# A change to a kernel

A Trainium2 kernel in Tile for eight cores. Each change is traced through the code before it is run; then its result is given, and at the end why.

## The inputs

From the reference program:

~~~python
D_MODEL = 2048
BATCH = 1
SEQ = 256
DEPTH = 2
HEAD_DIM = 128
ROPE_THETA = 10000.0
GRID_W = 64
BLOCK = 128
EPS = 1e-6
NEG_INF = -1e30
A_HEADS = 4
A_KV = 2
A_WINDOW = 128
B_HEADS = 4
B_KV = 4
B_PATTERNS = ((128, 1), (512, 4), (2048, 16))
C_HEADS = 4
C_KV = 2
D_HEADS = 4
D_KV = 4
NA_ROWS = 8
NA_COLS = 16
MIXER_HEADS = ((A_HEADS, A_KV), (B_HEADS, B_KV), (C_HEADS, C_KV), (D_HEADS, D_KV))
N_BRANCH = 4
BRANCH_W = A_HEADS * HEAD_DIM
IN_COLS = sum((2 * h + 2 * kv) * HEAD_DIM for h, kv in MIXER_HEADS)
kernel_name = "hybrid_gated_parallel_mixers_encoder"
_drawn_inputs = setup_float32
def setup_float32(seed: int = 0) -> dict:
    key = jax.random.key(0)
    ks = jax.random.split(key, 14)
    nrm = jax.random.normal
    f32 = jnp.float32
    return {
        "x": nrm(ks[0], (BATCH, SEQ, D_MODEL), f32),
        "c": nrm(ks[1], (BATCH, D_MODEL), f32),
        "norm_g": 1.0 + 0.02 * nrm(ks[2], (DEPTH, D_MODEL), f32),
        "w_ada": nrm(ks[3], (DEPTH, D_MODEL, 3 * D_MODEL), f32) * D_MODEL ** -0.5,
        "b_ada": 0.01 * nrm(ks[4], (DEPTH, 3 * D_MODEL), f32),
        "w_in": nrm(ks[5], (DEPTH, D_MODEL, IN_COLS), f32) * D_MODEL ** -0.5,
        "a_sink": nrm(ks[6], (DEPTH, A_HEADS), f32),
        "c_q_norm": 1.0 + 0.02 * nrm(ks[7], (DEPTH, HEAD_DIM), f32),
        "c_k_norm": 1.0 + 0.02 * nrm(ks[8], (DEPTH, HEAD_DIM), f32),
        "d_rel_bias": 0.1 * nrm(ks[9], (DEPTH, D_HEADS, 2 * NA_ROWS - 1, 2 * NA_COLS - 1), f32),
        "w_gate_merge": nrm(ks[10], (DEPTH, D_MODEL, N_BRANCH * D_MODEL), f32) * D_MODEL ** -0.5,
        "w_branch": nrm(ks[11], (DEPTH, N_BRANCH, BRANCH_W, D_MODEL), f32) * BRANCH_W ** -0.5,
        "w_out": nrm(ks[12], (DEPTH, D_MODEL, D_MODEL), f32) * D_MODEL ** -0.5,
        "final_g": 1.0 + 0.02 * nrm(ks[13], (D_MODEL,), f32),
    }
def setup_float32(seed=0):
    import zlib
    import numpy as np
    out = dict(_drawn_inputs(seed))
    spreads = {}
    factors = {'norm_g': 4.406,
     'b_ada': 4.149,
     'a_sink': 8.0,
     'c_q_norm': 8.0,
     'c_k_norm': 8.0,
     'd_rel_bias': 5.105,
     'final_g': 2.791}
    for name, (base, spread) in spreads.items():
        noise = np.random.default_rng([zlib.crc32(name.encode()), seed]).standard_normal(out[name].shape)
        drawn = base * np.exp(spread * noise) if base else spread * noise
        out[name] = __import__('jax').numpy.asarray(drawn.astype(out[name].dtype))
    for name, factor in factors.items():
        out[name] = (out[name] * factor).astype(out[name].dtype)
    return out
def setup_inputs():
    return {k: jnp.asarray(v).astype(jnp.bfloat16) for k, v in setup_float32(0).items()}
~~~

## The kernel

This version passes the check below. Parts that the changes do not touch are left out, as marked.

~~~python
import numpy as np
import ml_dtypes
from concourse import mybir
import concourse.bass as bass
BF = mybir.dt.bfloat16
F32 = mybir.dt.float32
H = mybir.dt.float16
FR = mybir.dt.float32r
AF = mybir.ActivationFunctionType
OP = mybir.AluOpType
AX = mybir.AxisListType
EPS = 1e-6
NEG = -1e30
D = 2048
T = 256
KT = 16
NW = 20
PACE = 4
def input_shard_spec():
    return {
        "w_out": (None, None, ("core_a", "core_b", "hbm")),
        "w_branch": (None, None, None, ("core_a", "core_b", "hbm")),
    }
def _rope(pos, dim):
    inv = 10000.0 ** (-np.arange(0, dim, 2, dtype=np.float32) / dim)
    ang = pos.astype(np.float32)[:, None] * inv[None, :]
    ang = np.concatenate([ang, ang], axis=-1)
    return np.cos(ang).T, np.sin(ang).T
def _rot(dim):
    h = dim // 2
    m = np.zeros((dim, dim), np.float32)
    for o in range(h):
        m[o + h, o] = -1.0
        m[o, o + h] = 1.0
    return m
def _constants():
    pos = np.arange(T)
    c1, s1 = _rope(pos, 128)
    cr, sr = _rope(pos // 64, 64)
    cc, sc = _rope(pos % 64, 64)
# ... lines 41 to 43 left out
    one, zero = np.ones((128, T), np.float32), np.zeros((128, T), np.float32)
    cos = [c1, c1, np.concatenate([cr, cc]), one]
    sin = [s1, s1, np.concatenate([sr, sc]), zero]
    rot = [_rot(128), _rot(128), r64, np.zeros((128, 128), np.float32)]
    q, k = pos[:, None], pos[None, :]
    band = np.where(np.abs(q - k) <= 128, 0.0, NEG)
    cnt = (np.abs(q - k) <= 64).astype(int) + ((q - k) % 4 == 0) + ((q - k) % 16 == 0)
    dil = np.where(cnt > 0, np.log(np.maximum(cnt, 1)), NEG)
    cs = np.clip(q % 64 - 8, 0, 48)
    na = np.where((k % 64 >= cs) & (k % 64 < cs + 16), 0.0, NEG)
    bias = [band, dil, np.zeros((T, T)), na]
    bf = np.zeros((4, 128, 2 * T + 128 + 2 * T), np.float32)
    for n in range(4):
        bf[n, :, 0:256] = cos[n]
        bf[n, :, 256:512] = sin[n]
        bf[n, :, 512:640] = rot[n]
        bf[n, :, 640:896] = bias[n][:128]
        bf[n, :, 896:1152] = bias[n][128:]
    fl = np.zeros((4, 128, 8), np.float32)
    for n in range(4):
        fl[n, :, 0] = n == 2
        fl[n, :, 1] = n != 2
        fl[n, :, 2] = (n == 2) / 128.0
        fl[n, :, 3] = EPS if n == 2 else 1.0
        fl[n, :, 4] = n == 3
        fl[n, :, 5] = n == 0
        fl[n, :, 6] = 0.0 if n == 0 else NEG
        fl[n, :, 7] = EPS
    return bf, fl
def kernel(tc, ins, outs):
    nc = tc.nc
    ins = {k: v[tuple(slice(None) for _ in v.shape)] for k, v in ins.items()}
    cbf, cfl = _constants()
    d_cbf = nc.inline_tensor(cbf, name="k_cbf")
    d_cfl = nc.inline_tensor(cfl, name="k_cfl")
    d_id = nc.inline_tensor(np.eye(128).astype(ml_dtypes.bfloat16), name="k_id")
    d_idf = nc.inline_tensor(np.eye(128).astype(np.float32), name="k_idf")
    d_scr = nc.dram_tensor("d_scr", [64, 4, 576], BF)
    def ids(eng):
        p = eng.partition_id()
        n = (p >> 1).with_bounds(min_val=0, max_val=3)
        s = p & 1
        return p, n, s
    sp, sn, ss = ids(nc.sync)
    ap_, an, as_ = ids(nc.scalar)
    vp, vn, vs = ids(nc.vector)
    gp, gn, gs = ids(nc.gpsimd)
    def sel(n, s, hl):
        bd = n & 1
        if hl == 0:
            return (1 - bd) * s
        return 1 - (1 - bd) * (1 - s)
    with tc.sbuf_pool(name="sb", bufs=1) as pool, \
            tc.sbuf_pool(name="wp", bufs=NW) as wpool, \
            tc.sbuf_pool(name="wk", bufs=1) as wk, \
            tc.sbuf_pool(name="wk4", bufs=4) as wk4, \
            tc.psum_pool(name="pa", bufs=4) as pa, \
            tc.psum_pool(name="pb", bufs=4) as pb:
        def mk(shape, dt, name, tag=None):
            return pool.tile(shape, dt, tag=tag or name, name=name)
        def psa(name):
            return pa.tile([128, 512], F32, tag="a", name=name)
        def psb(name, dt=F32):
            return pb.tile([128, 512 if dt == F32 else 1024], dt, tag="b", name=name)
        hist = []
        def paced(inst):
            if len(hist) >= PACE:
                tc.add_manual_dep(inst.ins, hist[-PACE].ins.name,
                                  mybir.DependencyInfo(mybir.DependencyClass.Sync, mybir.DependencyReason.DATA),
                                  reason="pace")
            hist.append(inst)
        W = {}
        queue = []
        dmas = {}
        def sync_dep(frm, to, why):
            tc.add_manual_dep(frm.ins, to.ins.name,
                              mybir.DependencyInfo(mybir.DependencyClass.Sync, mybir.DependencyReason.DATA), reason=why)
        def hold(key, hf, inst):
            sync_dep(dmas[key, hf], inst, "hold")
        def want(key, src):
            queue.append((key, src, 0))
            queue.append((key, src, 1))
        def want2(k1, s1, k2, s2):
            for hf in range(2):
                queue.append((k1, s1, hf))
                queue.append((k2, s2, hf))
        def feed(n):
            for _ in range(n):
                if not queue:
                    return
                key, src, hf = queue.pop(0)
                t = wpool.tile([128, 8, 256], BF, tag="w", name=f"w_{key}{hf}")
                for q in range(2):
                    k0 = hf * 8 + q * 4
                    i = nc.sync.dma_start(out=t[:, q * 4:q * 4 + 4],
                                          in_=src.rearrange("(k p) c -> p k c", p=128)[:, k0:k0 + 4])
                    paced(i)
                    dmas.setdefault((key, hf), i)
                W[key, hf] = t
        def wt(key, k, lo=0, hi=256):
            return W[key, k // 8][:, k % 8, lo:hi]
        base = sn * 1536 + (sn >> 1) * 512
        bd = sn & 1
# ... lines 147 to 153 left out
        def w_ada(l, ch):
            return ins["w_ada"][l][:, bass.ds(sp * 256 + ch * D, 256)]
        def w_in(l, c):
            return ins["w_in"][l][:, bass.ds(off[c], 256)]
        def w_gate(l, n):
            return ins["w_gate_merge"][l][:, bass.ds(sp * 256 + n * D, 256)]
        want("ada01", w_ada(0, 1))
        want("ada00", w_ada(0, 0))
        for l in range(2):
            want2(f"q{l}", w_in(l, "q"), f"k{l}", w_in(l, "k"))
            want(f"v{l}", w_in(l, "v"))
            want(f"g{l}", w_in(l, "g"))
            for n in range(4):
                want(f"g{l}{n}", w_gate(l, n))
            want(f"br{l}", ins["w_branch"][l].rearrange("n w c -> (n w) c"))
            want(f"ada{l}2", w_ada(l, 2))
            if l == 0:
                want("ada11", w_ada(1, 1))
            want(f"o{l}", ins["w_out"][l])
            if l == 0:
                want("ada10", w_ada(1, 0))
        ident = mk([128, 128], BF, "ident")
        nc.scalar.dma_start(out=ident[:], in_=d_id[:])
        crow = mk([20, 128], BF, "crow")
        nc.sync.dma_start(out=crow[0:16, :], in_=ins["c"].rearrange("o (k p) -> (o k) p", p=128))
        nc.scalar.dma_start(out=crow[16:18, :], in_=ins["c_q_norm"])
        nc.scalar.dma_start(out=crow[18:20, :], in_=ins["c_k_norm"])
        xt = mk([128, 2, D], BF, "xt")
        for t in range(2):
            paced(nc.sync.dma_start(out=xt[:, t, :], in_=ins["x"][0, t * 128:(t + 1) * 128, :]))
        feed(8)
        wsb = mk([4, 576], BF, "wsb")
        nc.vector.memset(wsb[:], 0.0)
        brow = mk([128, 128], BF, "brow")
        nc.scalar.dma_start(out=brow[0:96, :], in_=ins["b_ada"].rearrange("l (k p) -> (l k) p", p=128))
        nc.scalar.dma_start(out=brow[96:128, :], in_=ins["norm_g"].rearrange("l (k p) -> (l k) p", p=128))
        flg = mk([128, 8], F32, "flg")
        nc.gpsimd.dma_start(out=flg[:], in_=d_cfl[bass.ds(gn, 1)].rearrange("o p f -> (o p) f"))
        wdst = wsb[:, 64:512].rearrange("a (i c) -> a i c", c=64)[:, :, 17:48]
        for l in range(2):
            nc.gpsimd.dma_start(out=wdst[2 * l:2 * l + 2],
                                in_=ins["d_rel_bias"][l][bass.ds(gs * 2, 2), 4:11, :])
        cst = mk([128, 1152], F32, "cst")
        d_c = d_cbf[bass.ds(sn, 1)].rearrange("o p f -> (o p) f")
        paced(nc.sync.dma_start(out=cst[:, 0:640], in_=d_c[:, 0:640]))
        feed(4)
        paced(nc.sync.dma_start(out=cst[:, 640:1152], in_=d_c[:, 640:1152]))
        feed(8)
        xo = mk([128, 2, 256], BF, "xo")
        ones = mk([128, 128], BF, "ones")
        nc.vector.memset(ones[:], 1.0)
        onesf = mk([128, 128], F32, "onesf")
        nc.vector.memset(onesf[:], 1.0)
        identf = mk([128, 128], F32, "identf")
        nc.gpsimd.tensor_copy(identf[:], ident[:])
        onesr = mk([128, 128], FR, "onesr")
        nc.vector.tensor_copy(onesr[:], onesf[:])
        ccol = mk([128, 20], F32, "ccol")
        th = mk([128, 16], F32, "th")
        cond = mk([128, 16], H, "cond")
        bcol = mk([128, 2, 3, 2], F32, "bcol")
        gcol = mk([128, 2, 2], F32, "gcol")
        def cond_setup():
            ps = psb("ps_c", BF)
            nc.tensor.transpose(ps[:, 0:20], crow[:, :], ident[0:20, 0:20])
            nc.vector.tensor_copy(ccol[:], ps[:, 0:20])
            nc.scalar.activation(th[:], ccol[:, 0:16], AF.Tanh, scale=0.5)
            nc.scalar.preload_act_table_set("natural_log_exp_and_others")
            nc.vector.tensor_scalar(th[:], th[:], 1.0, 0.5, OP.add, OP.mult)
            nc.vector.tensor_tensor(cond[:], th[:], ccol[:, 0:16], OP.mult)
        def bias_setup():
            ps = psb("ps_b", BF)
            nc.tensor.transpose(ps[:, 0:128], brow[:], ident[:])
            nc.vector.tensor_copy(bcol[:].rearrange("p l c m -> p (l c) m"),
                                  ps[:, 0:96].rearrange("p (l r m) -> p l r m", l=6, m=2)[:, :, bass.ds(vp, 1), :]
                                  .rearrange("p l r m -> p l (r m)"))
            nc.vector.tensor_copy(gcol[:], ps[:, 96:128].rearrange("p (l r m) -> p l r m", l=2, m=2)
                                  [:, :, bass.ds(vp, 1), :].rearrange("p l r m -> p l (r m)"))
        def ada(l, ch):
            p = psb(f"ps_ada{l}{ch}")
            o = mk([128, 2], F32, f"ada{l}{ch}")
            for m in range(2):
                for k in range(KT):
                    nc.tensor.matmul(p[:, m:m + 1], lhsT=wt(f"ada{l}{ch}", k, m * 128, (m + 1) * 128), rhs=cond[:, k:k + 1],
                                     start=(k == 0), stop=(k == KT - 1))
            nc.vector.tensor_tensor(o[:], p[:, 0:2], bcol[:, l, ch, :], OP.add)
            return o
        ag_as = mk([128, 8, 4], F32, "ag_as")
        ag_s1 = mk([128, 8, 2], F32, "ag_s1")
        ag_y = mk([128, 8, 512], H, "ag_y")
        ag_m = [mk([128, 8, 256], H, f"ag_m{i}") for i in range(2)]
        ag_x = [mk([128, 8, 256], H, f"ag_x{i}") for i in range(2)]
        ag_q = [mk([8, 128], F32, f"ag_q{i}") for i in range(2)]
        ag_oq = [mk([128, 8, 1 + i], F32, f"ag_oq{i}") for i in range(2)]
        ag_of = [mk([128, 8, 256 if i == 0 else 128], H, f"ag_of{i}") for i in range(3)]
        allb = [ag_as, ag_s1, ag_y, *ag_m, *ag_x, *ag_q, *ag_oq, *ag_of]
        eng = {mybir.EngineType.PE, mybir.EngineType.Activation, mybir.EngineType.DVE, mybir.EngineType.Pool}
        with tc.collective(replica_groups=[list(range(8))], shared_outs=[b[:] for b in allb], sems=18) as cc, \
                tc.manual_schedule(engines=eng):
            cond_setup()
            nsem = [0]
            def gather(dst, src, pat="R p f -> S p R f"):
                i = nsem[0]
                nsem[0] += 1
                inc = cc.remote_dma_broadcast_einops(dst[:], src, remote_sem=cc.sems[i], repeat=pat)
                def wait():
                    cc.wait_inc(cc.sems[i], inc, acquire=[dst[:]])
                return wait
            ssq = mk([128, 2], F32, "ssq")
            hT = mk([128, KT, 256], H, "hT0")
            jv = hT[:].rearrange("p (a k) t -> p a (k t)", a=2)
            nc.scalar.activation(jv[:, 0, :], xt[:, 0, :], AF.Square, accum_out=ssq[:, 0:1])
            nc.scalar.activation(jv[:, 1, :], xt[:, 1, :], AF.Square, accum_out=ssq[:, 1:2])
            rst = mk([128, 2], F32, "rst")
            xT = mk([128, KT, 256], BF, "xT", tag="xT")
            for g in range(8):
                ps = psb(f"ps_t{g}", BF)
                for j in range(2):
                    for t in range(2):
                        k = g * 2 + j
                        nc.tensor.transpose(ps[:, j * 256 + t * 128:j * 256 + t * 128 + 128],
                                            xt[:, t, k * 128:(k + 1) * 128], ident[:])
                nc.vector.tensor_copy(xT[:, 2 * g:2 * g + 2, :].rearrange("p k t -> p (k t)"), ps[:, 0:512])
            bias_setup()
            nc.scalar.activation(rst[:], ssq[:], AF.Ln, scale=1.0 / D, bias=flg[:, 7:8])
            nc.scalar.activation(rst[:], rst[:], AF.Exp, scale=-0.5)
            asend = mk([128, 4], F32, "asend")
            o = ada(0, 1)
            nc.vector.scalar_tensor_tensor(asend[:, 0:2], o[:], 1.0, gcol[:, 0, :], OP.add, OP.mult)
            o = ada(0, 0)
            ia = nc.vector.tensor_copy(asend[:, 2:4], o[:])
            hold("q0", 1, ia)
            wt_as = gather(ag_as, asend[:])
            dg = mk([128, 2, 128], F32, "dg")
            psR0 = psb("psR0")
            for t in range(2):
                nc.vector.tensor_scalar(dg[:, t, :], identf[:], rst[:, t:t + 1], None, OP.mult)
                nc.tensor.matmul(psR0[:, t * 128:(t + 1) * 128], lhsT=onesf[:], rhs=dg[:, t, :], start=True, stop=True)
            R0 = mk([128, 256], F32, "R0")
            nc.vector.tensor_copy(R0[:], psR0[:, 0:256])
            rotm = mk([128, 128], FR, "rotm")
            identr = mk([128, 128], FR, "identr")
            nc.gpsimd.tensor_copy(identr[:], identf[:])
            identh = mk([128, 128], H, "identh")
            nc.gpsimd.tensor_copy(identh[:], ident[:])
            nc.gpsimd.dma_start(out=d_scr[:].rearrange("c a w -> a c w"),
                                in_=wsb[:].rearrange("a (o w) -> a o w", o=1).broadcast_to([4, 64, 576]))
            shr = mk([128, 4, 448], BF, "shr")
            for rr in range(2):
                nc.gpsimd.dma_start(out=shr[rr * 64:rr * 64 + 64],
                                    in_=bass.AP(tensor=d_scr[:].tensor, offset=64 + 32 - 64 * rr,
                                                ap=[[4 * 576 - 1, 64], [576, 4], [1, 448]]))
            snk = mk([128, 8], BF, "snk")
            nc.gpsimd.dma_start(out=snk[:], in_=ins["a_sink"].rearrange("l h -> (l h)").partition_broadcast(128))
            for t in range(2):
                nc.gpsimd.dma_start(out=xo[:, t, :], in_=ins["x"][0, t * 128:(t + 1) * 128, bass.ds(gp * 256, 256)])
            fgb = mk([128, 256], BF, "fgb")
            nc.gpsimd.dma_start(out=fgb[:], in_=ins["final_g"][bass.ds(gp * 256, 256)].partition_broadcast(128))
            feed(4)
            warm = psb("warm")
            for i in range(4):
                nc.tensor.matmul(warm[:], lhsT=ident[:], rhs=xT[:, 2 * i:2 * i + 2, :].rearrange("p k t -> p (k t)"),
                                 start=True, stop=True)
            wt_as()
            for k in range(KT):
                hx = wk4.tile([128, 256], F32, tag="hx", name=f"hx0{k}")
                a, b = ag_as[:, k // 2, k % 2:k % 2 + 1], ag_as[:, k // 2, 2 + k % 2:3 + k % 2]
                nc.vector.scalar_tensor_tensor(hx[:], xT[:, k, :], a, R0[:], OP.mult, OP.mult)
                if k % 3 == 2:
                    nc.vector.tensor_scalar(hT[:, k, :], hx[:], b, None, OP.add)
                else:
                    nc.scalar.activation(hT[:, k, :], hx[:], AF.Identity, bias=b)
            gc = mk([128, 4], F32, "gc")
            nc.vector.tensor_scalar(gc[:], ccol[:, 16:20], flg[:, 0:1], flg[:, 1:2], OP.mult, OP.add)
            nc.vector.tensor_scalar(gc[:, 0:2], gc[:, 0:2], 128.0 ** -0.5, None, OP.mult)
            def tables(l):
                d = {}
                for j, c in ((0, "q"), (2, "k")):
                    for i, f in enumerate("cs"):
                        d[f + c] = mk([128, 256], F32, f"t{f}{c}{l}", tag=f"t{f}{c}")
                        nc.vector.tensor_scalar(d[f + c][:], cst[:, i * 256:i * 256 + 256], gc[:, j + l:j + l + 1],
                                                None, OP.mult)
                return d
            td = tables(0)
            nc.vector.tensor_copy(rotm[:], cst[:, 512:640])
            snf = mk([128, 8], F32, "snf")
            nc.gpsimd.tensor_scalar(snf[:], snk[:], flg[:, 5:6], flg[:, 6:7], OP.mult, OP.add)
            snk2 = mk([128, 2, 2], F32, "snk2")
            nc.gpsimd.tensor_copy(snk2[:], snf[:].rearrange("p (l s h) -> p l s h", l=2, s=2)[:, :, bass.ds(gs, 1), :]
                                  .rearrange("p l s h -> p l (s h)"))
            btile = mk([128, 4, 2, 256], FR, "btile")
            def bias_tiles(l):
                for qt in range(2):
                    lo = 192 if qt == 0 else 64
                    for hl in range(2):
                        nc.vector.scalar_tensor_tensor(
                            btile[:, 2 * l + hl, qt, :], shr[:, 2 * l + hl, lo:lo + 256], flg[:, 4:5],
                            cst[:, 640 + qt * 256:896 + qt * 256], OP.mult, OP.add)
            xres = mk([128, 2, 256], F32, "xres")
            def own_x():
                ps = psb("ps_xo", BF)
                for m in range(2):
                    for t in range(2):
                        nc.tensor.transpose(ps[:, m * 256 + t * 128:m * 256 + t * 128 + 128],
                                            xo[:, t, m * 128:(m + 1) * 128], ident[:])
                nc.vector.tensor_copy(xres[:].rearrange("p m t -> p (m t)"), ps[:, 0:512])
            def bc(t):
                return t[:].rearrange("p (o t) -> p o t", o=1).broadcast_to([128, 2, 256])
            S = [dict(), dict()]
            def qk_proj(l, lo, hi):
                st = S[l]
                if lo == 0:
                    st["q"], st["k"] = psa(f"psq{l}"), psa(f"psk{l}")
                for k in range(KT):
                    for c in "qk":
                        for m in range(2):
                            nc.tensor.matmul(st[c][:, m * 256 + lo:m * 256 + hi],
                                             lhsT=wt(f"{c}{l}", k, m * 128, (m + 1) * 128),
                                             rhs=st["h"][:, k, lo:hi], start=(k == 0 and m == 0),
                                             stop=(k == KT - 1 and m == 1))
            def v_proj(l, t):
                st = S[l]
                if t == 0:
                    st["v"] = psb(f"psv{l}")
                for k in range(KT):
                    nc.tensor.matmul(st["v"][:, t * 256:(t + 1) * 256], lhsT=st["h"][:, k, t * 128:(t + 1) * 128],
                                     rhs=wt(f"v{l}", k), start=(k == 0), stop=(k == KT - 1))
            def g_proj(l, lo, hi):
                st = S[l]
                if lo == 0:
                    st["g"] = psa(f"psg{l}")
                for m in range(2):
                    for k in range(KT):
                        nc.tensor.matmul(st["g"][:, m * 256 + lo:m * 256 + hi],
                                         lhsT=wt(f"g{l}", k, m * 128, (m + 1) * 128),
                                         rhs=st["h"][:, k, lo:hi], start=(k == 0), stop=(k == KT - 1))
            def rope_in(l):
                st = S[l]
                psq, psk = st["q"], st["k"]
                sq = st["sq"] = wk.tile([128, 2, 512], FR, tag="sq", name=f"sq{l}")
                nc.scalar.activation(sq[:, 0, :], psq[:], AF.Square)
                nc.scalar.activation(sq[:, 1, :], psk[:], AF.Square)
                cqk = mk([128, 4, 512], FR, f"cqk{l}", tag="xt")
                cq, ck = st["c"] = cqk[:, 0:2, :], cqk[:, 2:4, :]
                q3 = psq[:].rearrange("p (h t) -> p h t", h=2)
                k3 = psk[:].rearrange("p (h t) -> p h t", h=2)
                for j, c in enumerate("cs"):
                    nc.vector.tensor_tensor(cq[:, j, :].rearrange("p (h t) -> p h t", h=2), q3,
                                            bc(td[l][c + "q"]), OP.mult)
                for j, c in enumerate("cs"):
                    for hl in range(2):
                        nc.vector.tensor_tensor(ck[:, j, hl * 256:(hl + 1) * 256].rearrange("p (o t) -> p o t", o=1),
                                                k3[:, bass.ds(sel(vn, vs, hl), 1), :],
                                                td[l][c + "k"][:].rearrange("p (o t) -> p o t", o=1), OP.mult)
            def rope(l):
                st = S[l]
                sq = st["sq"]
                vsb = st["vsb"] = wk.tile([128, 2, 2, 128], H, tag="v", name=f"v{l}")
                v4 = st["v"][:].rearrange("p (t h d) -> p t h d", t=2, h=2)
                for hl in range(2):
                    nc.scalar.activation(vsb[:, :, hl:hl + 1, :], v4[:, :, bass.ds(sel(an, as_, hl), 1), :], AF.Copy)
                ps_n = [psb(f"psn{l}{j}") for j in range(2)]
                F = wk.tile([128, 2, 512], F32, tag="F", name=f"F{l}")
                for j in range(2):
                    nc.tensor.matmul(ps_n[j][:], lhsT=onesr[:], rhs=sq[:, j, :], start=True, stop=True)
                ps_r = [psb(f"psr{l}{j}") for j in range(2)]
                for j, c in enumerate(st["c"]):
                    nc.tensor.matmul(ps_r[j][:], lhsT=identr[:], rhs=c[:, 0, :], start=True, stop=False)
                    nc.tensor.matmul(ps_r[j][:], lhsT=rotm[:], rhs=c[:, 1, :], start=False, stop=True)
                for j in range(2):
                    nc.scalar.activation(F[:, j, :], ps_n[j][:], AF.Ln, scale=flg[:, 2:3], bias=flg[:, 3:4])
                nc.scalar.activation(F[:].rearrange("p j t -> p (j t)"), F[:].rearrange("p j t -> p (j t)"),
                                     AF.Exp, scale=-0.5)
                qk = st["qk"] = wk.tile([128, 2, 512], FR, tag="sq", name=f"qk{l}")
                nc.vector.tensor_tensor(qk[:, 0, :], ps_r[0][:], F[:, 0, :], OP.mult)
                for hl in range(2):
                    nc.vector.tensor_tensor(
                        qk[:, 1, hl * 256:(hl + 1) * 256].rearrange("p (o t) -> p o t", o=1),
                        ps_r[1][:, hl * 256:(hl + 1) * 256].rearrange("p (o t) -> p o t", o=1),
                        F[:, 1, :].rearrange("p (h t) -> p h t", h=2)[:, bass.ds(sel(vn, vs, hl), 1), :], OP.mult)
            def scores(l):
                st = S[l]
                qk = st["qk"]
                ps_s = [psb(f"pss{l}{j}") for j in range(2)]
                for hl in range(2):
                    for qt in range(2):
                        nc.tensor.matmul(ps_s[hl][:, qt * 256:(qt + 1) * 256],
                                         lhsT=qk[:, 0, hl * 256 + qt * 128:hl * 256 + qt * 128 + 128],
                                         rhs=qk[:, 1, hl * 256:(hl + 1) * 256], start=True, stop=False)
                        nc.tensor.matmul(ps_s[hl][:, qt * 256:(qt + 1) * 256], lhsT=identr[:],
                                         rhs=btile[:, l * 2 + hl, qt, :], start=False, stop=True)
                mx = wk.tile([128, 2, 2], F32, tag="mx", name=f"mx{l}")
                se = wk.tile([128, 2, 2], F32, tag="se", name=f"se{l}")
                den = wk.tile([128, 2, 2], F32, tag="den", name=f"den{l}")
                P = st["P"] = wk.tile([128, 2, 512], H, tag="P", name=f"P{l}")
                for hl in range(2):
                    nc.vector.tensor_reduce(mx[:, hl, :], ps_s[hl][:].rearrange("p (a k) -> p a k", a=2), AX.X, OP.max)
                    nc.vector.tensor_scalar(mx[:, hl, :], mx[:, hl, :], snk2[:, l, hl:hl + 1], -1.0, OP.max, OP.mult)
                for hl in range(2):
                    for qt in range(2):
                        nc.scalar.activation(P[:, hl, qt * 256:(qt + 1) * 256], ps_s[hl][:, qt * 256:(qt + 1) * 256],
                                             AF.Exp, bias=mx[:, hl, qt:qt + 1], accum_out=den[:, hl, qt:qt + 1])
                    nc.scalar.activation(se[:, hl, :], mx[:, hl, :], AF.Exp, bias=snk2[:, l, hl:hl + 1])
                for hl in range(2):
                    nc.vector.tensor_tensor(den[:, hl, :], den[:, hl, :], se[:, hl, :], OP.add)
                    nc.vector.reciprocal(den[:, hl, :], den[:, hl, :])
                    for qt in range(2):
                        nc.vector.tensor_scalar(P[:, hl, qt * 256:(qt + 1) * 256], P[:, hl, qt * 256:(qt + 1) * 256],
                                                den[:, hl, qt:qt + 1], None, OP.mult)
                tg = wk.tile([128, 512], F32, tag="tg", name=f"tg{l}")
                nc.scalar.activation(tg[:], st["g"][:], AF.Tanh, scale=0.5)
                u = st["u"] = wk.tile([128, 512], F32, tag="u", name=f"u{l}")
                nc.vector.scalar_tensor_tensor(u[:], tg[:], 1.0, st["g"][:], OP.add, OP.mult)
            def gates(l, hf, n, ms=(0, 1), act=True):
                st = S[l]
                pr = n // 2
                if n % 2 == 0 and 0 in ms:
                    st["pz", hf, pr] = psa(f"pz{l}{hf}{pr}")
                p = st["pz", hf, pr]
                for m in ms:
                    c = (n % 2) * 256 + m * 128
                    for k in range(KT):
                        nc.tensor.matmul(p[:, c:c + 128], lhsT=wt(f"g{l}{n}", k, m * 128, (m + 1) * 128),
                                         rhs=st["h"][:, k, hf * 128:(hf + 1) * 128], start=(k == 0), stop=(k == KT - 1))
                if n % 2 and 1 in ms and act:
                    gate_act(l, hf, pr)
            def gate_act(l, hf, pr):
                st = S[l]
                if True:
                    p = st["pz", hf, pr]
                    z = st["zt", hf, pr] = wk.tile([128, 512], H, tag=f"zt{hf}{pr}", name=f"zt{l}{hf}{pr}")
                    nc.scalar.activation(z[:], p[:], AF.Tanh, scale=0.5)
            def p_transpose(l):
                st = S[l]
                pt = st["pt"] = wk.tile([128, 2, 512], H, tag="pt", name=f"pt{l}")
                for hl in range(2):
                    pp = psb(f"pp{l}{hl}", H)
                    for kt in range(2):
                        for qt in range(2):
                            nc.tensor.transpose(pp[:, kt * 256 + qt * 128:kt * 256 + qt * 128 + 128],
                                                st["P"][:, hl, qt * 256 + kt * 128:qt * 256 + kt * 128 + 128], identh[:])
                    nc.vector.tensor_copy(pt[:, hl, :], pp[:, 0:512])
            def attend(l):
                st = S[l]
                psy = psb(f"psy{l}")
                for hl in range(2):
                    for kt in range(2):
                        nc.tensor.matmul(psy[:, hl * 256:(hl + 1) * 256], lhsT=st["vsb"][:, kt, hl, :],
                                         rhs=st["pt"][:, hl, kt * 256:(kt + 1) * 256], start=(kt == 0), stop=(kt == 1))
                ysb = wk.tile([128, 512], H, tag="ysb", name=f"ysb{l}")
                nc.vector.scalar_tensor_tensor(ysb[:], psy[:], 0.25, st["u"][:], OP.mult, OP.mult)
                st["wy"] = gather(ag_y, ysb[:])
            y2 = ag_y[:].rearrange("p r (h t) -> p (r h) t", h=2)
            m2 = [t[:].rearrange("p r (h t) -> p (r h) t", h=2) for t in ag_m]
            def branch(l, hf, hook=None):
                st = S[l]
                if hf == 0:
                    st["wy"]()
                msb = wk.tile([128, 256], H, tag=f"msb{hf}", name=f"msb{l}{hf}")
                acc = wk.tile([128, 256], H, tag="acc", name=f"acc{l}{hf}")
                for n in range(4):
                    pj = psa(f"pj{l}{hf}{n}")
                    for m in range(2):
                        c = m * 128
                        for j in range(4):
                            k = n * 4 + j
                            nc.tensor.matmul(pj[:, c:c + 128], lhsT=wt(f"br{l}", k, m * 128, (m + 1) * 128),
                                             rhs=y2[:, k, hf * 128:(hf + 1) * 128], start=(j == 0), stop=(j == 3))
                    c = (n % 2) * 256
                    o = acc if n == 0 else wk4.tile([128, 512], H, tag="hx", name=f"mt{l}{hf}{n}")[:, 0:256]
                    nc.vector.scalar_tensor_tensor(o if n else o[:], st["zt", hf, n // 2][:, c:c + 256], 1.0, pj[:, 0:256],
                                                   OP.add, OP.mult)
                    if n:
                        nc.vector.tensor_tensor((msb if n == 3 else acc)[:], acc[:], o, OP.add)
                    if hook:
                        hook(n)
                st["wm", hf] = gather(ag_m[hf], msb[:])
            xsend = mk([128, 2, 2, 128], H, "xsend")
            sqx = mk([128, 2, 2, 128], BF, "sqx")
            qs = mk([1, 2, 128], F32, "qs")
            Rb = mk([128, 2, 128], F32, "Rb")
            wx = {}
            def out0(hf, gate, a1):
                st = S[0]
                st["wm", hf]()
                pso = psa(f"pso0{hf}")
                for m in range(2):
                    for k in range(KT):
                        nc.tensor.matmul(pso[:, m * 128:(m + 1) * 128], lhsT=wt("o0", k, m * 128, (m + 1) * 128),
                                         rhs=m2[hf][:, k, :], start=(k == 0), stop=(k == KT - 1))
                for m in range(2):
                    xr = xres[:, m, hf * 128:(hf + 1) * 128]
                    nc.vector.scalar_tensor_tensor(xr, pso[:, m * 128:(m + 1) * 128], gate[:, m:m + 1],
                                                   xr, OP.mult, OP.add)
                    nc.scalar.activation(sqx[:, hf, m, :], xr, AF.Square)
                    nc.vector.tensor_scalar(xsend[:, hf, m, :], xr, a1[:, m:m + 1], None, OP.mult)
                wx["x", hf] = gather(ag_x[hf], xsend[:, hf].rearrange("p m t -> p (m t)"))
            def out0_ssq(hf):
                psqx = psb(f"psqx{hf}")
                for m in range(2):
                    nc.tensor.matmul(psqx[0:1, 0:128], lhsT=ones[:, 0:1], rhs=sqx[:, hf, m, :],
                                     start=(m == 0), stop=(m == 1))
                i = nc.vector.tensor_copy(qs[:, hf, :], psqx[0:1, 0:128])
                wx["q", hf] = gather(ag_q[hf], qs[:, hf, :], "R p f -> S (R p) f")
                return i
            def h1_rstd(hf):
                wx["q", hf]()
                psR = psb(f"psR{hf}")
                nc.tensor.matmul(psR[:, 0:128], lhsT=onesf[0:8, :], rhs=ag_q[hf][:], start=True, stop=True)
                nc.scalar.activation(Rb[:, hf, :], psR[:, 0:128], AF.Ln, scale=1.0 / D, bias=flg[:, 7:8])
                nc.scalar.activation(Rb[:, hf, :], Rb[:, hf, :], AF.Exp, scale=-0.5)
            def h1(hf, gr):
                st = S[1]
                x2 = ag_x[hf][:].rearrange("p r (h t) -> p (r h) t", h=2)
                for g in gr:
                    if g == 0:
                        wx["x", hf]()
                    hx = wk4.tile([128, 2, 128], F32, tag="hx", name=f"hx1{hf}{g}")
                    nc.vector.tensor_tensor(hx[:], x2[:, 2 * g:2 * g + 2, :],
                                            Rb[:, hf:hf + 1, :].broadcast_to([128, 2, 128]), OP.mult)
                    if g % 2:
                        nc.vector.tensor_scalar(st["h"][:, 2 * g, hf * 128:(hf + 1) * 128], hx[:, 0, :],
                                                ag_s1[:, g, 0:1], None, OP.add)
                    else:
                        nc.scalar.activation(st["h"][:, 2 * g, hf * 128:(hf + 1) * 128], hx[:, 0, :],
                                             AF.Identity, bias=ag_s1[:, g, 0:1])
                    nc.scalar.activation(st["h"][:, 2 * g + 1, hf * 128:(hf + 1) * 128], hx[:, 1, :],
                                         AF.Identity, bias=ag_s1[:, g, 1:2])
            S[0]["h"] = hT
            td = [td]
            qk_proj(0, 0, 256)
            feed(4)
            rope_in(0)
            bias_tiles(0)
            v_proj(0, 0)
            v_proj(0, 1)
            feed(2)
            rope(0)
            g_proj(0, 0, 256)
            feed(2)
            scores(0)
            gates(0, 0, 0)
            gates(0, 0, 1)
            p_transpose(0)
            gates(0, 0, 2)
            attend(0)
            gates(0, 0, 3)
            td.append(tables(1))
            own_x()
            gates(0, 1, 0)
            feed(2)
            gates(0, 1, 1)
            bias_tiles(1)
            branch(0, 0)
            gate0 = ada(0, 2)
            gates(0, 1, 2)
            a1 = mk([128, 2], F32, "a1")
            o = ada(1, 1)
            nc.vector.scalar_tensor_tensor(a1[:], o[:], 1.0, gcol[:, 1, :], OP.add, OP.mult)
            feed(8)
            out0(0, gate0, a1)
            gates(0, 1, 3, (0,))
            i = out0_ssq(0)
            hold("k1", 1, i)
            gates(0, 1, 3, (1,))
            nc.scalar.preload_act_table_set("natural_log_exp_and_others")
            feed(2)
            s1 = ada(1, 0)
            wt_s1 = gather(ag_s1, s1[:])
            feed(2)
            S[1]["h"] = mk([128, KT, 256], H, "hT1", tag="xT")
            def hook(n):
                if n == 1:
                    h1_rstd(0)
                    wt_s1()
                if n == 2:
                    h1(0, (0,))
            branch(0, 1, hook)
            feed(2)
            h1(0, range(1, 8))
            qk_proj(1, 0, 128)
            out0(1, gate0, a1)
            feed(2)
            v_proj(1, 0)
            i = out0_ssq(1)
            feed(2)
            hold("g11", 1, i)
            g_proj(1, 0, 128)
            h1_rstd(1)
            gates(1, 0, 0)
            h1(1, range(8))
            qk_proj(1, 128, 256)
            feed(4)
            rope_in(1)
            v_proj(1, 1)
            feed(2)
            g_proj(1, 128, 256)
            feed(2)
            rope(1)
            gates(1, 0, 1, act=False)
            scores(1)
            gate_act(1, 0, 0)
            gates(1, 0, 2)
            gates(1, 0, 3)
            p_transpose(1)
            gates(1, 1, 0)
            attend(1)
            gates(1, 1, 1)
            gates(1, 1, 2)
            branch(1, 0)
            gates(1, 1, 3)
            nc.scalar.preload_act_table_set("natural_log_exp_and_others")
            branch(1, 1)
            gate1 = ada(1, 2)
            gT = mk([128, 2, 128], F32, "gT", tag="dg")
            psgr = psb("psgr")
            psxt = psb("psxt")
            xtok = mk([128, 2, 256], F32, "xtok")
            gR = mk([128, 256], F32, "gR")
            for m in range(2):
                for t in range(2):
                    nc.tensor.transpose(psxt[:, t * 256 + m * 128:t * 256 + m * 128 + 128],
                                        xres[:, m, t * 128:(t + 1) * 128], identf[:])
            for m in range(2):
                nc.vector.tensor_scalar(gT[:, m, :], onesf[:], gate1[:, m:m + 1], None, OP.mult)
                nc.tensor.matmul(psgr[:, m * 128:(m + 1) * 128], lhsT=gT[:, m, :], rhs=identf[:],
                                 start=True, stop=True)
            nc.vector.tensor_copy(xtok[:].rearrange("p t c -> p (t c)"), psxt[:])
# ... lines 682 to 684 left out
            xf = mk([128, 2, 256], F32, "xf")
            jq = mk([128, 256], BF, "jq")
            wt_o, wt_oq = [], []
            sm = mk([128, 2], F32, "sm")
# ... lines 689 to 731 left out
~~~

## The check

Each version is built for the chip and then run in the instruction-level simulator with its race detector on. The run must end, and the outputs must be finite and agree with the reference within bounds. A version can fail by a data race, a semaphore race, a deadlock, NaN or inf, wrong values, a read of memory that it has not written, or a refusal by the build. The simulator fills memory that was never written with NaN and refuses most reads of bytes that still belong to an earlier tile. Tile gives a tile its slot at its first write; tiles of one tag take their slots in the order in which the code first writes them, while other ready work may be reordered; a deadlock over slots is found when the kernel is built. The race detector takes semaphore waits and drains, with what follows from them, as order. Queue order serves between TensorE's matmuls and transposes, except in the row-tile case below; on another engine it does not order a compute instruction's write after an earlier compute instruction's read, whatever the distance. It also counts as data races, when nothing orders them, two engines on one PSUM bank and 32-partition quadrant, reads included; two matmuls from different row tiles of one tiling mode into one bank and quadrant; and two Pool instructions in which different Q7 cores both read or both write the same 16 partitions, the cores being counted from each operand's start partition. A wait on an engine's compute instruction covers its earlier compute instructions. Most reads of SBUF or PSUM bytes last written under another tensor's name are refused, padding included.

## Change 1, to the kernel above

~~~diff
--- before.py
+++ after.py
@@ -78,7 +78,6 @@
     d_cfl = nc.inline_tensor(cfl, name="k_cfl")
     d_id = nc.inline_tensor(np.eye(128).astype(ml_dtypes.bfloat16), name="k_id")
     d_idf = nc.inline_tensor(np.eye(128).astype(np.float32), name="k_idf")
-    d_scr = nc.dram_tensor("d_scr", [64, 4, 576], BF)
     def ids(eng):
         p = eng.partition_id()
         n = (p >> 1).with_bounds(min_val=0, max_val=3)
@@ -167,10 +166,9 @@
                 want(f"g{l}{n}", w_gate(l, n))
             want(f"br{l}", ins["w_branch"][l].rearrange("n w c -> (n w) c"))
             want(f"ada{l}2", w_ada(l, 2))
+            want(f"o{l}", ins["w_out"][l])
             if l == 0:
                 want("ada11", w_ada(1, 1))
-            want(f"o{l}", ins["w_out"][l])
-            if l == 0:
                 want("ada10", w_ada(1, 0))
         ident = mk([128, 128], BF, "ident")
         nc.scalar.dma_start(out=ident[:], in_=d_id[:])
@@ -199,7 +197,6 @@
         feed(4)
         paced(nc.sync.dma_start(out=cst[:, 640:1152], in_=d_c[:, 640:1152]))
         feed(8)
-        xo = mk([128, 2, 256], BF, "xo")
         ones = mk([128, 128], BF, "ones")
         nc.vector.memset(ones[:], 1.0)
         onesf = mk([128, 128], F32, "onesf")
@@ -239,7 +236,7 @@
             nc.vector.tensor_tensor(o[:], p[:, 0:2], bcol[:, l, ch, :], OP.add)
             return o
         ag_as = mk([128, 8, 4], F32, "ag_as")
-        ag_s1 = mk([128, 8, 2], F32, "ag_s1")
+        ag_s1 = mk([128, 8, 4], F32, "ag_s1")
         ag_y = mk([128, 8, 512], H, "ag_y")
         ag_m = [mk([128, 8, 256], H, f"ag_m{i}") for i in range(2)]
         ag_x = [mk([128, 8, 256], H, f"ag_x{i}") for i in range(2)]
@@ -296,17 +293,13 @@
             nc.gpsimd.tensor_copy(identr[:], identf[:])
             identh = mk([128, 128], H, "identh")
             nc.gpsimd.tensor_copy(identh[:], ident[:])
-            nc.gpsimd.dma_start(out=d_scr[:].rearrange("c a w -> a c w"),
-                                in_=wsb[:].rearrange("a (o w) -> a o w", o=1).broadcast_to([4, 64, 576]))
             shr = mk([128, 4, 448], BF, "shr")
             for rr in range(2):
-                nc.gpsimd.dma_start(out=shr[rr * 64:rr * 64 + 64],
-                                    in_=bass.AP(tensor=d_scr[:].tensor, offset=64 + 32 - 64 * rr,
-                                                ap=[[4 * 576 - 1, 64], [576, 4], [1, 448]]))
+                nc.gpsimd.dma_start(out=shr[rr * 64:rr * 64 + 64].rearrange("c a j -> a c j"),
+                                    in_=bass.AP(tensor=wsb[:].tensor, offset=64 + 32 - 64 * rr,
+                                                ap=[[576, 4], [-1, 64], [1, 448]]))
             snk = mk([128, 8], BF, "snk")
             nc.gpsimd.dma_start(out=snk[:], in_=ins["a_sink"].rearrange("l h -> (l h)").partition_broadcast(128))
-            for t in range(2):
-                nc.gpsimd.dma_start(out=xo[:, t, :], in_=ins["x"][0, t * 128:(t + 1) * 128, bass.ds(gp * 256, 256)])
             fgb = mk([128, 256], BF, "fgb")
             nc.gpsimd.dma_start(out=fgb[:], in_=ins["final_g"][bass.ds(gp * 256, 256)].partition_broadcast(128))
             feed(4)
@@ -350,13 +343,7 @@
                             btile[:, 2 * l + hl, qt, :], shr[:, 2 * l + hl, lo:lo + 256], flg[:, 4:5],
                             cst[:, 640 + qt * 256:896 + qt * 256], OP.mult, OP.add)
             xres = mk([128, 2, 256], F32, "xres")
-            def own_x():
-                ps = psb("ps_xo", BF)
-                for m in range(2):
-                    for t in range(2):
-                        nc.tensor.transpose(ps[:, m * 256 + t * 128:m * 256 + t * 128 + 128],
-                                            xo[:, t, m * 128:(m + 1) * 128], ident[:])
-                nc.vector.tensor_copy(xres[:].rearrange("p m t -> p (m t)"), ps[:, 0:512])
+            nc.gpsimd.tensor_copy(xres[:], xT[:, bass.ds(gp * 2, 2), :])
             def bc(t):
                 return t[:].rearrange("p (o t) -> p o t", o=1).broadcast_to([128, 2, 256])
             S = [dict(), dict()]
@@ -533,7 +520,7 @@
             qs = mk([1, 2, 128], F32, "qs")
             Rb = mk([128, 2, 128], F32, "Rb")
             wx = {}
-            def out0(hf, gate, a1):
+            def out0(hf, gate):
                 st = S[0]
                 st["wm", hf]()
                 pso = psa(f"pso0{hf}")
@@ -541,13 +528,20 @@
                     for k in range(KT):
                         nc.tensor.matmul(pso[:, m * 128:(m + 1) * 128], lhsT=wt("o0", k, m * 128, (m + 1) * 128),
                                          rhs=m2[hf][:, k, :], start=(k == 0), stop=(k == KT - 1))
+                st["pso", hf] = pso
+            def out0_x(hf, gate):
+                pso = S[0]["pso", hf]
+                for m in range(2):
+                    xr = xres[:, m, hf * 128:(hf + 1) * 128]
+                    i = nc.vector.scalar_tensor_tensor(xsend[:, hf, m, :], pso[:, m * 128:(m + 1) * 128],
+                                                       gate[:, m:m + 1], xr, OP.mult, OP.add)
+                wx["x", hf] = gather(ag_x[hf], xsend[:, hf].rearrange("p m t -> p (m t)"))
+                nc.scalar.activation(sqx[:, hf], xsend[:, hf], AF.Square)
                 for m in range(2):
                     xr = xres[:, m, hf * 128:(hf + 1) * 128]
                     nc.vector.scalar_tensor_tensor(xr, pso[:, m * 128:(m + 1) * 128], gate[:, m:m + 1],
                                                    xr, OP.mult, OP.add)
-                    nc.scalar.activation(sqx[:, hf, m, :], xr, AF.Square)
-                    nc.vector.tensor_scalar(xsend[:, hf, m, :], xr, a1[:, m:m + 1], None, OP.mult)
-                wx["x", hf] = gather(ag_x[hf], xsend[:, hf].rearrange("p m t -> p (m t)"))
+                return i
             def out0_ssq(hf):
                 psqx = psb(f"psqx{hf}")
                 for m in range(2):
@@ -571,14 +565,13 @@
                     hx = wk4.tile([128, 2, 128], F32, tag="hx", name=f"hx1{hf}{g}")
                     nc.vector.tensor_tensor(hx[:], x2[:, 2 * g:2 * g + 2, :],
                                             Rb[:, hf:hf + 1, :].broadcast_to([128, 2, 128]), OP.mult)
-                    if g % 2:
-                        nc.vector.tensor_scalar(st["h"][:, 2 * g, hf * 128:(hf + 1) * 128], hx[:, 0, :],
-                                                ag_s1[:, g, 0:1], None, OP.add)
-                    else:
-                        nc.scalar.activation(st["h"][:, 2 * g, hf * 128:(hf + 1) * 128], hx[:, 0, :],
-                                             AF.Identity, bias=ag_s1[:, g, 0:1])
-                    nc.scalar.activation(st["h"][:, 2 * g + 1, hf * 128:(hf + 1) * 128], hx[:, 1, :],
-                                         AF.Identity, bias=ag_s1[:, g, 1:2])
+                    for j in range(2):
+                        o = st["h"][:, 2 * g + j, hf * 128:(hf + 1) * 128]
+                        sc, sh = ag_s1[:, g, j:j + 1], ag_s1[:, g, 2 + j:3 + j]
+                        if j == 0 and g % 2:
+                            nc.vector.tensor_scalar(o, hx[:, j, :], sc, sh, OP.mult, OP.add)
+                        else:
+                            nc.scalar.activation(o, hx[:, j, :], AF.Identity, bias=sh, scale=sc)
             S[0]["h"] = hT
             td = [td]
             qk_proj(0, 0, 256)
@@ -599,7 +592,6 @@
             attend(0)
             gates(0, 0, 3)
             td.append(tables(1))
-            own_x()
             gates(0, 1, 0)
             feed(2)
             gates(0, 1, 1)
@@ -607,49 +599,50 @@
             branch(0, 0)
             gate0 = ada(0, 2)
             gates(0, 1, 2)
-            a1 = mk([128, 2], F32, "a1")
-            o = ada(1, 1)
-            nc.vector.scalar_tensor_tensor(a1[:], o[:], 1.0, gcol[:, 1, :], OP.add, OP.mult)
             feed(8)
-            out0(0, gate0, a1)
+            out0(0, gate0)
+            out0_x(0, gate0)
             gates(0, 1, 3, (0,))
-            i = out0_ssq(0)
-            hold("k1", 1, i)
+            out0_ssq(0)
             gates(0, 1, 3, (1,))
             nc.scalar.preload_act_table_set("natural_log_exp_and_others")
             feed(2)
-            s1 = ada(1, 0)
-            wt_s1 = gather(ag_s1, s1[:])
+            branch(0, 1)
             feed(2)
             S[1]["h"] = mk([128, KT, 256], H, "hT1", tag="xT")
-            def hook(n):
-                if n == 1:
-                    h1_rstd(0)
-                    wt_s1()
-                if n == 2:
-                    h1(0, (0,))
-            branch(0, 1, hook)
-            feed(2)
-            h1(0, range(1, 8))
+            h1_rstd(0)
+            as1 = mk([128, 4], F32, "as1")
+            o = ada(1, 1)
+            nc.vector.scalar_tensor_tensor(as1[:, 0:2], o[:], 1.0, gcol[:, 1, :], OP.add, OP.mult)
+            feed(2)
+            o = ada(1, 0)
+            i = nc.vector.tensor_copy(as1[:, 2:4], o[:])
+            hold("q1", 0, i)
+            wt_s1 = gather(ag_s1, as1[:])
+            feed(2)
+            out0(1, gate0)
+            wt_s1()
+            h1(0, range(0, 3))
+            i = out0_x(1, gate0)
+            hold("k1", 1, i)
+            feed(2)
+            h1(0, range(3, 8))
             qk_proj(1, 0, 128)
-            out0(1, gate0, a1)
-            feed(2)
-            v_proj(1, 0)
-            i = out0_ssq(1)
-            feed(2)
-            hold("g11", 1, i)
-            g_proj(1, 0, 128)
+            out0_ssq(1)
             h1_rstd(1)
-            gates(1, 0, 0)
             h1(1, range(8))
             qk_proj(1, 128, 256)
             feed(4)
             rope_in(1)
+            v_proj(1, 0)
             v_proj(1, 1)
             feed(2)
-            g_proj(1, 128, 256)
-            feed(2)
             rope(1)
+            g_proj(1, 0, 256)
+            feed(2)
+            scores(1)
+            gates(1, 0, 0)
+            gates(1, 0, 1)
             gates(1, 0, 1, act=False)
             scores(1)
             gate_act(1, 0, 0)
~~~

### Trace

1. The hunks in order.
 - `d_scr` (DRAM [64,4,576]) goes.
 - Weight queue: `o0` moves ahead of `ada11`.
 - `xo` goes; `ag_s1` grows from [128,8,2] to [128,8,4] F32.
 - `shr` is now filled by two Pool DMAs directly from SBUF `wsb`, with a hand-built source pattern and a rearranged destination. The `xo` loads go.
 - `own_x` is replaced by a Pool copy `xT` -> `xres`.
 - `out0` is split: `out0` does matmuls into `pso0{hf}`; `out0_x` writes `xsend`, gathers it, squares it, then updates `xres`.
 - `h1` takes scale and shift from `ag_s1`.
 - The schedule: `a1` and the branch hook go, `as1` comes, the holds move, `g_proj(1)` is whole, and `scores(1)`, `gates(1,0,0)` and `gates(1,0,1)` are added before the existing tail.

2. Weight queue: does every use follow its `feed`, and can slots lock? Tile numbers are now ada01 0-1, ada00 2-3, q0/k0 4-7, v0 8-9, g0 10-11, g00..g03 12-19, br0 20-21, ada02 22-23, o0 24-25, ada11 26-27, ada10 28-29, q1/k1 30-33, v1 34-35, g1 36-37, g10..g13 38-45, br1 46-47, ada12 48-49, o1 50-51. Feeds reach 24 before the collective, 28 at the warm-up, then 30, 32 and 34 in `rope`/`g_proj`, wait on the tally: the warm-up `feed(4)` gives 28 and `feed(4)` after `qk_proj(0)` gives 32.

3. Correction of that tally: 8+4+8 = 20 before the collective, 24 at the warm-up, 28 after `qk_proj(0)`, then 30, 32, 34, 36 wherever `feed(2)` stands, the last of these not present: after `v_proj` 30, after `g_proj` 32, after `gates(0,1,0)` 34, after `feed(8)` 42. Then 44, 46, 48, 50 and 52 before `h1(0, range(3, 8))`. `qk_proj(1,0,128)` needs tile 33, long queued. Tile 33 takes the slot of tile 13 (`g00` second half), last read in `gates(0,1,0)`. Tile 44 takes that of tile 26 (`ada11`), last read in `ada(1, 1)`, which needs nothing later than 27. Tile 51 takes that of 31, freed by the second half of `qk_proj(1)`, which needs at most 33. No slot cycle.

4. Holds: in `sync_dep(dmas[key, hf], inst, "hold")` the first argument waits, as in `paced`. So q1's first half (tile 30) waits on the `as1` copy, and k1's second half (tile 33) on the second `xsend` write of `out0_x(1)`. Does either instruction need those tiles? `as1` needs ada11 and ada10 (26-29), ahead of tile 30. `out0_x(1)` needs `o0` (24-25), `h1(0, 0..2)` and `wt_s1`, all from tiles up to 29. The first reader of tile 33 is `qk_proj(1,0,128)`, coded after it. The waits run one way only.

5. `nc.gpsimd.tensor_copy(xres[:], xT[:, bass.ds(gp * 2, 2), :])`: SBUF to SBUF, bf16 to fp32, so the Trainium skill's ban on Pool touching PSUM is not met. For core 7 the chunks are 14-15, in range of 16. `xT[:, k, t]` holds x columns k*128+p, so chunks 2*gp and 2*gp+1 are the former `xo` columns. The eight DVE copies write all of `xT` beforehand. `hT1` reuses tag "xT" but is first written in `h1`, and Tile orders that after this reader. Closed.

6. `out0_x`: `xsend[:, hf, m]` = pso*gate + xr in fp16, one PSUM tensor input, [128,128] each; legal. ACT then squares `xsend[:, hf]`, [128,2,128] into `sqx[:, hf]`. The `xres` update follows and repeats the sum. Does the gather read `xsend` while it changes? Each half is written once. `pso01` stays in one of four "a" slots while only `psq1` and `psk1` are allocated after it: three live. Closed.

7. `h1` algebra: formerly x*a1 was sent and then multiplied by Rb; now x is sent and `hx*sc + sh` applied. `as1[:,0:2]` = (ada11+1)*g and `as1[:,2:4]` = ada10, matching `ag_s1[:, g, j]` and `[2+j]`. `wt_s1()` stands before the first `h1(0, ...)`. `h1_rstd(0)` has its `wx["q",0]` from `out0_ssq(0)`. Values agree. The gather count stays one for s1 and two each for x and q, so `sems` is unaffected in the printed part.

8. The doubled tail: `scores(1)` runs twice. Are its inputs still intact? `qk` (tag "sq"), `btile`, `snk2` and `psg1` are not overwritten. The second call takes new `P`, `mx`, `den`, `u` tiles under bufs=1 tags, and the first ones have no later reader. `gates(1,0,1)` repeats columns 256-511 of `pz100` with `start` at k=0, so it overwrites with the same sums; the ACT tanh read and the PE rewrite hit one tile, which Tile orders. Wasteful, with the same numbers.

9. The `shr` DMAs. Source: `offset=64 + 32 - 64 * rr`, `ap=[[576, 4], [-1, 64], [1, 448]]` on `wsb` [4,576]. For rr=0: c=0 spans 96..543, c=63 spans 33..480; inside the row, all written by `memset`. For rr=1: c=0 spans 32..479, c=32 spans 0..447, c=33 starts at -1, c=63 spans -31..416. The row begins at 0.

10. Was that start harmless in the DRAM form? There `c*(4*576-1) + 32` with c=63 is 63*2304 - 31, inside `d_scr`; it fell in the previous copy's zero tail. The minimum over c was 32, never below the tensor. Now partition 0 with c=63 asks for element -31 of the tensor. On a flat reading the address is below the tensor altogether; for partitions 1-3 it would be the preceding partition's tail. The Trainium skill, on SBUF, says later dims step along the same partition, and on DMA that running outside the tensor does not wrap but touches whatever is allocated beside it. Either way up to 62 bytes before `wsb` are read. `bias_tiles` uses only columns 64..447 of `shr`, so columns 0..30 are never used, but the DMA still reads their source.

11. Destination: `shr[rr * 64:rr * 64 + 64].rearrange("c a j -> a c j")` puts a (step 448, count 4) in dim 0 and the 64 partitions in dim 1. The Trainium skill's DMA page warns that a non-leading dim stepping whole partitions builds, runs and mis-addresses, since the partition comes from dim 0. Under that rule most of `shr` would stay unwritten, and `bias_tiles` reads all 128 partitions, so NaN or unwritten bytes would follow. A builder may refuse such a form instead; the printed lines do not show it.

12. Forecast. Scheduling, holds, slots and the doubled calls close. The `shr` fill does not: its second DMA reads from 31 elements ahead of `wsb` on every schedule, and its destination walks partitions in a later dim. The source access comes first, so an out-of-bounds or foreign-bytes read is the likeliest first failure, with a refusal at build next. `_constants`, `out1` and the store are partly left out and do not bear on this.

Verdict before the run: it reads memory that it has not written, or goes out of bounds (chance of passing: 10 in 100).

### Result

The version was refused by the build.

~~~text
ValueError: I-388: neuron-cc cannot compile the DMA traced at kernel.py:298. Its destination access pattern on shr_387 is [[448, 4], [1792, 64], [1, 448]] ([step, count] in elements, after Bass reshaped it to match the other side), starting at element 0. Dim 0 has a step of 448, but dim 0 on SB visits partitions, which are 1792 elements apart in this tensor. To stay inside one partition, make that partition dim 0 with a count of 1 and put the steps in later dims, for example tile[p : p + 1, :].rearrange("o (a b) -> o a b", b=...). To visit several partitions, step a multiple of 1792 elements, or issue one DMA for each step of dim 0.
~~~

## Trying a fix

Step 11 found it: dim 0 of `[[448, 4], [1792, 64], [1, 448]]` steps over `a` inside a partition, while the 1792-element partition step stands second. The DRAM copy `d_scr` lets `shr` lead with its partitions, and removes the start at element -31 from step 10.

~~~diff
--- before.py
+++ after.py
@@ -79,4 +79,5 @@
     d_id = nc.inline_tensor(np.eye(128).astype(ml_dtypes.bfloat16), name="k_id")
     d_idf = nc.inline_tensor(np.eye(128).astype(np.float32), name="k_idf")
+    d_scr = nc.dram_tensor("d_scr", [64, 4, 576], BF)
     def ids(eng):
         p = eng.partition_id()
@@ -294,9 +295,11 @@
             identh = mk([128, 128], H, "identh")
             nc.gpsimd.tensor_copy(identh[:], ident[:])
+            nc.gpsimd.dma_start(out=d_scr[:].rearrange("c a w -> a c w"),
+                                in_=wsb[:].rearrange("a (o w) -> a o w", o=1).broadcast_to([4, 64, 576]))
             shr = mk([128, 4, 448], BF, "shr")
             for rr in range(2):
-                nc.gpsimd.dma_start(out=shr[rr * 64:rr * 64 + 64].rearrange("c a j -> a c j"),
-                                    in_=bass.AP(tensor=wsb[:].tensor, offset=64 + 32 - 64 * rr,
-                                                ap=[[576, 4], [-1, 64], [1, 448]]))
+                nc.gpsimd.dma_start(out=shr[rr * 64:rr * 64 + 64],
+                                    in_=bass.AP(tensor=d_scr[:].tensor, offset=64 + 32 - 64 * rr,
+                                                ap=[[4 * 576 - 1, 64], [576, 4], [1, 448]]))
             snk = mk([128, 8], BF, "snk")
             nc.gpsimd.dma_start(out=snk[:], in_=ins["a_sink"].rearrange("l h -> (l h)").partition_broadcast(128))
~~~

Both `shr` loads again have the form that the passing kernel used: 64 partitions lead, and the source stays between elements 32 and 147456 of `d_scr`. No SBUF is added. The remaining risk lies in what the refusal hid: the Pool copy into `xres`, the moved holds, the split `out0` and the doubled `scores(1)`. Recounted, these close, with 52 weight tiles fed and the holds pointing at work that needs tiles up to 29 only. Chance of passing: 77 in 100.

The patched version passed the check.

The run confirms that the restored fill builds and that what the refusal hid passes the check; the patched version was not run on a chip. The patch cures the fault. It gives up one part of the change, the fill of `shr` straight from `wsb` without DRAM. The other parts stay, the doubled `scores(1)` and `gates(1, 0, 1)` included. No other printed DMA brings a free axis of an SBUF tile ahead of its partitions.

## Why change 1 failed

In SBUF, dim 0 of a DMA's access pattern visits partitions; as the message puts it, to visit several partitions its step is a multiple of the tile's row (1792 elements here), or one DMA is issued for each step of dim 0. The message states this. The Trainium skill's DMA rules likewise take the partition from dim 0 only, and say that neuron-cc rejects the plain transposed form.

Before the change, the bounce through `d_scr` protected these lines. The walk down the diagonal lay in the DRAM source, where no dim stands for a partition, and `shr[rr * 64:rr * 64 + 64]` was written with its own partitions leading.

On a chip. The build refuses this version, so no program exists and nothing reaches a chip.

The trace in hindsight. Step 11 quoted the deciding destination and its dims, and mentioned that a builder may refuse it, but took the skill's "builds and runs" warning as the main outcome. The same table entry of that page adds that neuron-cc rejects the plain transposed form, and this is a plain transpose of partition and head axes. Step 11 wrote out the step of 448 but did not set it against the row of 4*448 = 1792 elements, which follows from the printed shape of `shr`.

Step 12 then ranked the source underrun first; a build refusal precedes any simulated read. The underrun of step 10 (index 32 - 63 = -31) is real arithmetic, but no run reached it, and the patched version does not have it.

A smaller slip: step 2's feed tally was wrong, and step 3 corrects it. Step 6 counts `pso01` as live beside `psq1` and `psk1`, but its last use, in `out0_x(1, gate0)`, is coded before `qk_proj(1, 0, 128)`; the step's conclusion holds. Step 10's account of the old DRAM offsets and step 9's source spans recount correctly.

To carry over. When the SBUF side of a DMA, source or destination, is given a rearranged or hand-built access pattern, write out its [step, count] list and check that dim 0 steps a whole number of rows of that tile; a plain transpose that brings a free axis to the front is refused at build, before any suspicion about run-time bytes matters.
